# A change to a kernel

A Trainium2 kernel in raw Bass. Each change is traced through the code before it is run; then its result is given, and at the end why.

## The inputs

From the reference program:

~~~python
D_MODEL = 2048
BATCH = 1
SEQ = 256
DEPTH = 2
CHUNK = 64
D_MIX = D_MODEL
N_MIXERS = 4
GROUP_W = D_MIX // N_MIXERS
LRU_HEADS = 4
LRU_BLOCK = GROUP_W // LRU_HEADS
LRU_CONV = 4
LRU_C = 8.0
SCONV_W = 3
GLA_HEADS = 4
GLA_DK = GROUP_W // (2 * GLA_HEADS)
GLA_DV = GROUP_W // GLA_HEADS
GLA_RANK = 16
GLA_TAU = 16.0
ATT_HEADS = 4
ATT_HD = GROUP_W // ATT_HEADS
ATT_PREV_CHUNKS = 8
ATT_BAND = ATT_PREV_CHUNKS + 1
REL_CLIP = 256
N_GROUPS = 4
EXPERTS_PER_GROUP = 4
N_EXPERTS = N_GROUPS * EXPERTS_PER_GROUP
TOP_K = 2
D_EXPERT = D_MODEL // 4
LN_EPS = 1e-5
RMS_EPS = 1e-6
DN_ALPHA = (2 * DEPTH) ** 0.25
DN_BETA = (8 * DEPTH) ** -0.25
IN_SPLITS = (GROUP_W, GROUP_W,
             GROUP_W, GROUP_W, GROUP_W,
             GLA_HEADS * GLA_DK, GLA_HEADS * GLA_DK, GROUP_W, GROUP_W, GLA_RANK,
             GROUP_W, GROUP_W, GROUP_W)
D_IN = sum(IN_SPLITS)
SPLIT_POINTS = tuple(int(p) for p in np.cumsum(IN_SPLITS)[:-1])
~~~

The reference program's inputs, by name, type and shape:

~~~text
x: float32 [1, 256, 2048]
ln0_g: float32 [2048]
ln0_b: float32 [2048]
w_in: float32 [2, 2048, 5648]
conv_a_w: float32 [2, 4, 512]
conv_a_b: float32 [2, 512]
lru_wa: float32 [2, 4, 128, 128]
lru_ba: float32 [2, 512]
lru_wx: float32 [2, 4, 128, 128]
lru_bx: float32 [2, 512]
lru_lam: float32 [2, 512]
conv_b_w: float32 [2, 3, 512]
gla_wa2: float32 [2, 16, 256]
gla_ba2: float32 [2, 256]
gla_norm_w: float32 [2, 512]
att_rel_bias: float32 [2, 4, 513]
w_out: float32 [2, 2048, 2048]
ln1_g: float32 [2, 2048]
ln1_b: float32 [2, 2048]
w_rg: float32 [2, 2048, 4]
b_rg: float32 [2, 4]
w_re: float32 [2, 2048, 16]
b_re: float32 [2, 16]
w_gate: float32 [2, 16, 2048, 512]
w_up: float32 [2, 16, 2048, 512]
w_down: float32 [2, 16, 512, 2048]
ln2_g: float32 [2, 2048]
ln2_b: float32 [2, 2048]
~~~

## The kernel

This version passes the check below. Parts that the changes do not touch are left out, as marked.

~~~python
from contextlib import ExitStack
import itertools
import numpy as np
import concourse.bass as bass
from concourse import mybir
F32 = mybir.dt.float32
F32R = mybir.dt.float32r
I32 = mybir.dt.int32
U32 = mybir.dt.uint32
ALU = mybir.AluOpType
ACT = mybir.ActivationFunctionType
AX = mybir.AxisListType
P = 128
BLK = 32
# ... lines 15 to 17 left out
W_IN = [("cqk", 2560), ("ax", 0), ("cv", 3072), ("dq", 4112), ("dk", 4624), ("cg", 3584), ("dv", 5136),
# ... lines 19 to 23 left out
ROWS = {"conv_a_w": (0, 16), "conv_a_b": (16, 4), "lru_ba": (20, 4), "lru_bx": (24, 4), "lru_lam": (28, 4),
# ... lines 25 to 28 left out
        self.sem, self.per_layer = sem, per_layer
    def at(self, layer, k):
        return layer * self.per_layer + k
def trunk(nc, x, ln0_g, ln0_b, w_in, conv_a_w, conv_a_b, lru_wa, lru_ba, lru_wx, lru_bx, lru_lam, conv_b_w,
# ... lines 33 to 35 left out
    L, E = w_gate.shape[0], w_gate.shape[1]
# ... lines 37 to 40 left out
    CH = 64
    HEADS = 4
    G = w_rg.shape[2]
    NR = G + E
    NB_MAX = 2 * T // BLK + E
    N_IN = len(W_IN)
    N_OUT = D // 512
    NQ = 4 * (N_IN + N_OUT)
    UNITS = 6
# ... lines 50 to 57 stand in the diff
    LRU_C, TAU = 8.0, 16.0
    ctx = ExitStack()
    with ctx:
        def sb(name, shape, dt=F32):
            return ctx.enter_context(nc.sbuf_tensor(name, shape, dt))
        def semaphore(name):
            return ctx.enter_context(nc.semaphore(name))
        def signal(name, per_layer):
            return Signal(semaphore(name), per_layer)
        h = sb("h", [P, NT, D])
        room_at = (nc.sbuf_base + 31) // 32 * 32
# ... lines 69 to 75 stand in the diff
            return room[:, (96 + kib) * KB:(96 + kib) * KB + words]
        def unit(kib):
            return area(kib, 1024)
        def late(kib, words):
            return room[:, (64 + kib) * KB:(64 + kib) * KB + words]
        def blocks(ap, n):
            return ap.rearrange("p (b t) -> p b t", b=n)
# ... lines 83 to 86 left out
        w_lo = [part(f"w_lo_{i}", [P, 4, 512], ring_at + 8 * 1024 * i) for i in range(UNITS)]
# ... lines 88 to 91 left out
        c_qk, a_qT, b_c = unit(48), unit(48), unit(48)
# ... lines 93 to 95 left out
        a_PT = blocks(area(52, HEADS * 384), HEADS)
# ... lines 97 to 99 left out
        r_g, a_H = unit(60), area(62, 1024)
        r_x, a_kT, b_h = unit(66), unit(66), unit(66)
        r_w = area(70, 1024).rearrange("p (m h j) -> p m h j", m=2, h=HEADS)
        r_d = unit(70)
        c_keT = area(74, 512).rearrange("p (t c) -> p t c", t=NT)
        c_scT = blocks(unit(76), 8)
        a_P = blocks(area(74, HEADS * 384), HEADS)
# ... lines 107 to 121 left out
        marked, weighed = (area(51, 4 * BLK)[:, i * NT * BLK:(i + 1) * NT * BLK].rearrange("p (t s) -> p t s", t=NT)
                           for i in range(2))
        slot_weight = area(51, 4 * BLK + 1)[:, 4 * BLK:4 * BLK + 1]
        wide = area(74, D)
        hmid, sgate, hmT = area(82, P), area(82, 2 * P)[:, P:2 * P], area(87, 2 * P)[:, P:2 * P]
        hot = area(87, NT * BLK).rearrange("p (t s) -> p t s", t=NT)
# ... lines 128 to 134 stand in the diff
        sp = sb("sp", [P, 4, L * 4])
        lnc = sb("lnc", [P, 1 + 2 * L, 2, KD])
        fold = sb("fold", [P, 32])
        below = sb("below", [P, 4, 4])
        iota = sb("iota", [P, BLK])
        limits = sb("limits", [P, T // BLK - 1])
        slot_of = sb("slot_of", [P, 1])
        stats = sb("stats", [P, NT, 4, 6])
        mv = sb("mv", [P, NT, 2])
        rstd = sb("rstd", [P, NT, 2])
        sums, mean_neg, eps_col = sb("sums", [P, NT, 5]), sb("mean_neg", [P, NT]), sb("eps_col", [P, 1])
        nmax, rsum = sb("nmax", [P, 2, HEADS]), sb("rsum", [P, 2, HEADS])
        blast = sb("blast", [P, 8])
        br = sb("br", [P, NR])
# ... lines 149 to 166 left out
        tab = small(426, (3, 16))
# ... lines 168 to 174 left out
        norm_rows = sb("norm_rows", [P, 512])
        carry = sb("carry", [P, 1])
        tabi = sb("tabi", [P, 6, 16], I32)
        first_key = sb("first_key", [P, 16])
        ps = ctx.enter_context(nc.psum_tensor("ps", [P, 8, 512], F32))
# ... lines 180 to 183 left out
        def slot_words(u):
            at = SLOT_KIB[u % SLOTS]
# ... lines 186 to 190 left out
        w_loaded = [semaphore(f"w_loaded_{i}") for i in range(UNITS)]
        w_rounded, w_split, w_used = (signal(n, NQ) for n in ("w_rounded", "w_split", "w_used"))
# ... lines 193 to 195 left out
        mask_ready = signal("mask_ready", 1)
# ... lines 197 to 203 left out
        consts = semaphore("consts")
# ... lines 205 to 214 left out
        z_evac = signal("z_evac", 2 * (N_IN - 1))
        out_first, res_add = signal("out_first", 1), signal("res_add", 2 * N_OUT)
        att_scores, att_max, att_exp, att_prob = (signal(n, 1) for n in ("att_scores", "att_max", "att_exp", "att_prob"))
# ... lines 218 to 229 left out
        mix_rounded, mix_split = signal("mix_rounded", 4), signal("mix_split", 4)
# ... lines 231 to 241 left out
        hot_ready, xrow_done, xrow_ready, xT_done, xe_ready, gu_done, sg_ready, hm_ready, hmT_done, hmT_ready = (
            semaphore(n) for n in ("hot_ready", "xrow_done", "xrow_ready", "xT_done", "xe_ready", "gu_done",
                                   "sg_ready", "hm_ready", "hmT_done", "hmT_ready"))
        y_done, y_ready, place_ready, sc_done, added = (
            semaphore(n) for n in ("y_done", "y_ready", "place_ready", "sc_done", "added"))
        gu_quarter, y_half = [semaphore(f"gu_quarter_{i}") for i in range(3)], semaphore("y_half")
        block = ctx.enter_context(nc.Block())
        def expert_row(eng, row, e):
            lo, hi = {0: (1, T // BLK), 1: (0, 4096), 2: (0, E - 1), 3: (1, 4096), 4: (E, NB_MAX), 5: (E - 1, 4096)}[row]
# ... lines 251 to 253 left out
        def load_parameters(eng, l):
            for name, ap in (("conv_a_w", conv_a_w), ("conv_b_w", conv_b_w)):
                r0, n = ROWS[name]
                eng.dma_start(par_rows[l * NROWS + r0:l * NROWS + r0 + n, :],
                              ap[l].rearrange("k (b c) -> (k b) c", c=P)).then_inc(par_loaded, 16)
            for name, ap in (("conv_a_b", conv_a_b), ("lru_ba", lru_ba), ("lru_bx", lru_bx), ("lru_lam", lru_lam),
                             ("gla_ba2", gla_ba2), ("gla_norm_w", gla_norm_w)):
                r0, n = ROWS[name]
                eng.dma_start(par_rows[l * NROWS + r0:l * NROWS + r0 + n, :],
                              ap[l].rearrange("(b c) -> b c", c=P)).then_inc(par_loaded, 16)
        @block.sync
        def _(eng):
            def load_quarter(l, n):
                s, q = n // 4, n % 4
                if s < N_IN:
                    c0 = W_IN[s][1]
                    src = w_in[l, :, c0:c0 + 512].rearrange("(p k) n -> p k n", k=KD)[:, 4 * q:4 * q + 4, :]
                else:
                    c0, k0 = (s - N_IN) * 512, MIX_K[q]
                    src = w_out[l, :, c0:c0 + 512].rearrange("(k p) n -> p k n", p=P)[:, k0:k0 + 4, :]
                if n >= UNITS:
                    eng.wait_ge(w_used.sem, w_used.at(l, n - UNITS + 1))
                eng.dma_start(w_raw(n % UNITS), src).then_inc(w_loaded[n % UNITS], 16)
# ... lines 277 to 289 stand in the diff
                            src = ((ln1_g, ln1_b), (ln2_g, ln2_b))[v % 2][m][v // 2]
                            eng.dma_start(lnc[:, v + 1, m, :], src.rearrange("(p k) -> p k", k=KD)).then_inc(lnc_loaded, 16)
                    for m in range(1, L):
                        load_parameters(eng, m)
                eng.wait_ge(pads_ready, l + 1)
                for c in range(4):
                    eng.dma_start(c_wa2[32 * c:32 * c + RANK, :], gla_wa2[l]).then_inc(small_loaded.sem, 16)
# ... lines 297 to 300 left out
            def weights(w, l, e):
                if e < FIXED:
                    return w[l, e]
                return w.rearrange("l e a b -> (l e) a b")[bass.ds(l * E + expert_regs["number"], 1)
                                                           ].rearrange("o a b -> (o a) b")
            def load_unit(l, u):
                e, i = u // PER_E, u % PER_E
                if e == FIXED and i == 0:
                    eng.wait_ge(tab_ready.sem, tab_ready.at(l, 1))
                if e >= FIXED and i == 0:
                    expert_regs["number"] = expert_row(eng, 2, e)
                if u >= SLOTS:
                    if u == SLOTS:
                        eng.wait_ge(tab_first.sem, tab_first.at(l, 1))
                    if u == SLOTS or (u - SLOTS) % PER_E == 0:
                        expert_regs["last_block"] = expert_row(eng, 3, (u - SLOTS) // PER_E)
# ... lines 317 to 329 stand in the diff
                if i < 4:
                    for m, w in enumerate((w_gate, w_up)):
                        src = weights(w, l, e).rearrange("(p k) n -> p k n", k=KD)
                        eng.dma_start(unit_gu(u)[:, m], src[:, 4 * i:4 * i + 4, :]).then_inc(unit_loaded[u % SLOTS], 16)
                else:
                    src = weights(w_down, l, e).rearrange("(k p) n -> p k n", p=P)
# ... lines 336 to 338 left out
            def load_vectors(g, b):
                for m, v in enumerate((g, b)):
                    eng.dma_start(gb_in[:, m, :], v.rearrange("(o n) -> o n", o=1).to_broadcast([P, D])
# ... lines 342 to 347 left out
            for l in range(L):
                for m, w in enumerate((lru_wa, lru_wx)):
                    eng.dma_start(r_w[:, m, :, :], w[l].rearrange("h i j -> i h j")).then_inc(lru_loaded.sem, 16)
                for n in range(UNITS, 18):
                    load_quarter(l, n)
                eng.wait_ge(gsc_done.sem, gsc_done.at(l, 1))
                rb = att_rel_bias[l]
                src = bass.AP(tensor=rb.tensor, offset=rb.offset + P + 1,
                              ap=[[1, P], [att_rel_bias.shape[2], HEADS], [1, T]])
                eng.dma_start(blocks(a_H, HEADS), src).then_inc(bias_loaded.sem, 16)
                eng.wait_ge(rows_zero, 1)
                for i, v in enumerate((ln1_b, ln1_g)):
                    eng.dma_start(norm_rows[i:P:BLK, :], v[l].rearrange("(c n) -> c n", c=4)).then_inc(gb1_loaded.sem, 16)
                for n in range(18, 40):
                    load_quarter(l, n)
                    if n in AHEAD_OF:
                        load_unit(l, AHEAD_OF[n])
                eng.wait_ge(att_pT.sem, att_pT.at(l, 1))
                eng.dma_start(wr[:, :, 0:G], w_rg[l].rearrange("(p k) g -> p k g", k=KD)).then_inc(router_loaded.sem, 16)
                eng.dma_start(wr[:, :, G:NR], w_re[l].rearrange("(p k) g -> p k g", k=KD)).then_inc(router_loaded.sem, 16)
                eng.dma_start(br[:, 0:G], b_rg[l:l + 1].to_broadcast([P, G])).then_inc(router_loaded.sem, 16)
                eng.dma_start(br[:, G:NR], b_re[l:l + 1].to_broadcast([P, E])).then_inc(router_loaded.sem, 16)
                for n in range(40, NQ):
# ... lines 371 to 377 stand in the diff
                else:
                    eng.wait_ge(y_done, expert_row(eng, 3, E - 1))
                    load_vectors(ln2_g[l], ln2_b[l])
            eng.wait_ge(h_ready, NT * L + 1)
            eng.dma_start(out[0, 0:P, :], h[:, 0, :]).then_inc(stored, 16)
            for i in range(2):
                sl = slice(i * D // 2, (i + 1) * D // 2)
                eng.wait_ge(h_ready, NT * L + 2 + i)
                eng.dma_start(out[0, P:T, sl], h[:, 1, sl]).then_inc(stored, 16)
            eng.wait_ge(stored, 16 * 3)
        def var_count(n, t):
# ... lines 389 to 395 stand in the diff
            eng.memset(carry[:], 0.0)
            eng.memset(norm_rows[:], 0.0)
# ... lines 398 to 405 stand in the diff
                              pattern=[[1, P]], channel_multiplier=-1)
            eng.iota(iota[:], pattern=[[1, BLK]], base=0, channel_multiplier=0,
                     allow_small_or_imprecise_dtypes=True)
            eng.iota(limits[:], pattern=[[BLK, T // BLK - 1]], base=BLK, channel_multiplier=0,
                     allow_small_or_imprecise_dtypes=True)
            eng.iota(first_key[:], pattern=[[-1, 16]], base=15, channel_multiplier=0,
# ... lines 412 to 414 left out
            eng.affine_select(out=below[:], in_=below[:], compare_op=ALU.is_gt, fill=0.0, base=0,
                              pattern=[[1, 4], [-1, 4]], channel_multiplier=0)
            for e in range(FIXED):
                eng.memset(first_key[:, e:e + 1], 1000.0 * (FIXED - e))
            eng.affine_select(out=causal[:, CH:P], in_=causal[:, CH:P], compare_op=ALU.is_ge, fill=0.0, base=-CH,
                              pattern=[[0, CH]], channel_multiplier=1).then_inc(consts, 1)
# ... lines 421 to 426 left out
            for l in range(L):
# ... lines 428 to 430 left out
                eng.memset(blocks(a_H, HEADS)[0:CH, :, 0:CH], NEG).then_inc(mask_ready.sem, 1)
                eng.wait_ge(gb_in_loaded, 32 * (l + 1))
                eng.wait_ge(w_used.sem, w_used.at(l, 21))
# ... lines 434 to 439 left out
        def _(eng):
            def round_w(l, n):
                if n >= 4:
                    eng.wait_ge(w_used.sem, w_used.at(l, n - 3))
                eng.wait_ge(w_loaded[n % UNITS], 16 * (l * (NQ // UNITS) + n // UNITS + 1))
                eng.activation(w_hi[n % 4][:], w_raw(n % UNITS), ACT.Copy).then_inc(w_rounded.sem, 1)
# ... lines 446 to 448 left out
            def transposed(n, c, dst):
                eng.wait_ge(xnT_done, n // 2 * 8 + c + 1)
                for k in (2 * c, 2 * c + 1):
                    last = eng.activation(dst[:, k, :], ps[:, c, (k % 2) * T:(k % 2) * T + T], ACT.Identity,
                                          bias=lnc[:, n, 1, k:k + 1], scale=lnc[:, n, 0, k:k + 1])
# ... lines 454 to 487 left out
            for l in range(L):
# ... lines 489 to 491 left out
                def evacuate(s, dst, func=ACT.Copy, scale=1.0):
                    b = 2 * (s % 2)
                    eng.wait_ge(w_used.sem, w_used.at(l, 4 * s + 4))
# ... lines 495 to 503 left out
                eng.activation(c_t1, c_t1, ACT.Exp)
                eng.drain()
                eng.activation(c_t1, c_t1, ACT.Ln, bias=1.0).then_inc(la_ln.sem, 1)
                rounds(9, 10)
                if l == 0:
                    eng.wait_ge(sp_in, 1)
                    eng.activation(sp[:, 1, :], sp[:, 1, :], ACT.Exp).then_inc(sp_exp, 1)
                rounds(10, 11)
                eng.wait_ge(bc_ready.sem, bc_ready.at(l, 1))
                eng.activation(c_qd, c_bcum, ACT.Exp, scale=1.0 / TAU)
                eng.activation(c_ki, c_bcum, ACT.Exp, scale=-1.0 / TAU)
                eng.activation(c_ke, c_t1, ACT.Exp, scale=1.0 / TAU)
                eng.activation(blast[:], c_bcum.rearrange("p (n c) -> p n c", c=CH)[:, :, CH - 1], ACT.Exp,
# ... lines 517 to 526 left out
                for m, (dst, name) in enumerate(((r_r, "lru_ba"), (r_i, "lru_bx"))):
                    for b in range(4):
                        col = ROWS[name][0] + b
                        last = eng.activation(dst[:, b * T:b * T + T], banks(4 + 2 * m, 2)[:, b * T:b * T + T],
                                              ACT.Sigmoid, bias=par[:, l, col:col + 1])
# ... lines 532 to 534 left out
                evacuate(3, a_qT, scale=float(P) ** -0.5)
# ... lines 536 to 542 left out
                for b in range(4):
                    last = eng.activation(r_r[:, b * T:b * T + T], r_r[:, b * T:b * T + T], ACT.Exp,
# ... lines 545 to 548 left out
                evacuate(4, a_kT)
# ... lines 550 to 554 left out
                eng.wait_ge(ms_done.sem, ms_done.at(l, 1))
                eng.activation(c_rs, banks(6, 2), ACT.Identity, bias=RMS_EPS, scale=1.0 / P)
                eng.drain()
                eng.activation(c_rs, c_rs, ACT.Sqrt).then_inc(ms_sqrt.sem, 1)
                rounds(25, 28)
                evacuate(5, c_g, ACT.Silu)
# ... lines 561 to 569 stand in the diff
                evacuate(6, a_v)
                rounds(32, 34)
                eng.wait_ge(gla_done.sem, gla_done.at(l, 1))
                eng.wait_ge(att_pT.sem, att_pT.at(l, 1))
                eng.activation(a_PT, ps[:, 4:8, 0:384], ACT.Copy).then_inc(att_pTs.sem, 1)
                rounds(34, 36)
# ... lines 576 to 591 left out
                eng.wait_ge(w_used.sem, w_used.at(l, 4 * N_IN))
# ... lines 593 to 595 left out
                rounds(47, NQ)
# ... lines 597 to 617 left out
                eng.activation(ex, ex, ACT.Exp).then_inc(ex_ready.sem, 1)
# ... lines 619 to 624 left out
                with eng.Fori(0, nb) as j:
                    g = g0 + j
                    eng.wait_ge(gu_done, g + 1)
# ... lines 628 to 639 left out
                for t in range(NT):
# ... lines 641 to 643 left out
                    eng.activation(wide, h[:, t, :], ACT.Square, bias=mean_neg[:, t:t + 1], accum_out=sums[:, t, 4:5])
                    eng.drain()
                    eng.activation(rstd[:, t, 0:1], sums[:, t, 4:5], ACT.Sqrt, bias=eps_col[:], scale=1.0 / D
# ... lines 647 to 652 left out
        def _(eng):
            def turn(n, early):
                def part(c, t):
                    for k in (2 * c, 2 * c + 1):
                        o = (k % 2) * T + t * P
                        last = eng.transpose(ps[:, c, o:o + P], h[:, t, k:D:KD], ident[:])
# ... lines 659 to 667 left out
            def keep_busy(n, bank):
                for _ in range(n):
                    eng.matmul(ps[:, bank, 0:P], ones[:], ident[:], start=True, stop=True)
            def after_turn(n):
                eng.wait_ge(hT_act, 2 * n + 1)
                keep_busy(6, 0)
            eng.wait_ge(consts, 1)
            keep_busy(28, 0)
            turn(0, range(8))
            after_turn(0)
            for l in range(L):
                def project(s, first, end, between=None):
# ... lines 680 to 682 left out
                    for q in range(first, end):
# ... lines 684 to 686 left out
                        for ks, o in itertools.product(parts, range(2 if name in TOKEN_MAJOR else 4)):
                            if s == 0 and o == 0:
                                eng.wait_ge(hT_split.sem, hT_split.at(l, q + 2 if q else ks[0] // 2 + 1))
                            for k in ks:
                                kk = 4 * q + k
                                hi, lo = w_hi[n % 4][:, k, :], w_lo[n % UNITS][:, k, :]
# ... lines 693 to 703 left out
                        last.then_inc(w_used.sem, 1)
                project(0, 0, 4)
                if l == 0:
                    eng.wait_ge(par_loaded, 16 * 8 * L)
                    eng.transpose(ps[:, 6, 0:L * NROWS], par_rows[0:L * NROWS, :], ident[0:L * NROWS, 0:L * NROWS]
                                  ).then_inc(par_T, 1)
                eng.wait_ge(small_loaded.sem, small_loaded.at(l, 80))
                for k in range(KD):
                    c = 32 * (k % 4)
                    last = eng.matmul(ps[c:c + 32, 4, 0:T], c_wca[:, k, :], hT[:, k, :], start=(k < 4), stop=(k >= KD - 4),
                                      tile_position=(0, c))
# ... lines 715 to 723 left out
                for b in range(2):
                    for t in range(NT):
                        last = eng.transpose(ps[:, 6, t * 256 + b * P:t * 256 + b * P + P],
                                             c_ke[:, b * T + t * P:b * T + t * P + P], ident[:])
                last.then_inc(ke_T.sem, 1)
                for par_ in range(2):
                    for b in range(2):
                        r0 = par_ * 64
                        for t in range(NT):
                            c0 = b * T + t * P
                            last = eng.matmul(ps[:, 4 + par_, (b * NT + t) * P:(b * NT + t) * P + P],
                                              c_ki[r0:r0 + 64, c0:c0 + P], c_qd[r0:r0 + 64, c0:c0 + P],
# ... lines 736 to 751 left out
                vv = blocks(c_v, NT)
                for n in range(3):
                    r0 = (n % 2) * CH
                    for b in range(2):
                        last = eng.matmul(ps[:, 4 + n, b * 256:b * 256 + 256],
                                          c_keT[r0:r0 + CH, n // 2, b * P:b * P + P],
                                          vv[r0:r0 + CH, n // 2, b * 256:b * 256 + 256], start=True, stop=True)
# ... lines 759 to 761 left out
                def gla_head(hd):
                    b, r0 = hd // 2, (hd % 2) * 64
                    for t in range(NT):
                        c0 = b * T + t * P
                        eng.matmul(ps[:, 4 + hd % 2, c0:c0 + P], vv[:, t, hd * P:hd * P + P],
                                   c_scT[:, (hd % 2) * 4 + b * NT + t, :], start=True, stop=False)
                        for n in (2 * t, 2 * t + 1):
                            if n:
                                o0 = b * T + n * CH
                                last = eng.matmul(ps[:, 4 + hd % 2, o0:o0 + CH], c_state[r0:r0 + 64, n - 1, b, :],
                                                  c_qd[r0:r0 + 64, b * T + n * CH:b * T + n * CH + CH],
# ... lines 773 to 775 left out
                gla_head(0)
                project(5, 1, 2, {(1, 1): lambda: gla_head(1)})
                gla_head(2)
                project(5, 2, 3, {(2, 1): lambda: gla_head(3).then_inc(go_done.sem, 1)})
                eng.wait_ge(sq_ready.sem, sq_ready.at(l, 1))
                for b in range(2):
                    last = eng.matmul(ps[:, 6 + b, :], ones[:], c_sq[:, b * 512:b * 512 + 512], start=True, stop=True)
# ... lines 783 to 799 stand in the diff
                for hd in range(HEADS):
                    for c in range(3):
                        last = eng.transpose(ps[:, 4 + hd, c * P:c * P + P], a_P[:, hd, c * P:c * P + P], ident[:])
                last.then_inc(att_pT.sem, 1)
                project(8, 0, 2)
                eng.wait_ge(att_pTs.sem, att_pTs.at(l, 1))
                eng.wait_ge(z_evac.sem, z_evac.at(l, 14))
                v = blocks(a_v, NT)
                for hd in range(HEADS):
                    o = ps[:, 4 + hd // 2, (hd % 2) * T:(hd % 2) * T + T]
                    eng.matmul(o, v[:, 0, hd * P:hd * P + P], a_PT[:, hd, 0:T], start=True, stop=False)
                    last = eng.matmul(o[:, P:T], v[:, 1, hd * P:hd * P + P], a_PT[:, hd, T:384], start=False, stop=True)
# ... lines 812 to 815 left out
                def turn_half(t):
                    eng.wait_ge(xn_ready[t], 2 * l + 2)
                    for b in range(4):
                        for k in range(4):
                            last = eng.transpose(ps[:, 4 - 4 * t + b, k * P:k * P + P], h[:, t, 4 * b + k:D:KD], ident[:])
                        last.then_inc(half_turned.sem, 1)
                def router(t):
                    eng.wait_ge(hr_act.sem, hr_act.at(l, 4 + 2 * t))
                    if t:
                        eng.wait_ge(hr_dve.sem, hr_dve.at(l, 2))
                    for k in range(KD):
                        c = 32 * (k % 4)
# ... lines 828 to 833 stand in the diff
                for c in range(N_OUT):
                    s = N_IN + c
                    b = 2 * (s % 2)
                    if c == 0:
                        eng.wait_ge(z_evac.sem, z_evac.at(l, 2 * (N_IN - 1)))
                    elif c >= 2:
                        eng.wait_ge(res_add.sem, res_add.at(l, 2 * (c - 2) + 2))
                    def half(q, t):
# ... lines 842 to 844 left out
                        for k in range(4):
                            hi, lo = w_hi[n % 4][:, k, :], w_lo[n % UNITS][:, k, :]
# ... lines 847 to 850 left out
                    if c < N_OUT - 1:
                        for q in range(4):
                            if c == 0:
                                eng.wait_ge(mix_split.sem, mix_split.at(l, q + 1))
                            elif c == 1 and q == 0:
                                eng.wait_ge(mixb_ready.sem, mixb_ready.at(l, 2))
                            half(q, 0)
                            half(q, 1).then_inc(w_used.sem, 1)
                    else:
# ... lines 860 to 862 left out
                        for q in range(4):
                            if q == 3:
                                turn_half(0)
                            half(q, 1).then_inc(w_used.sem, 1)
                    if c == 1:
                        eng.wait_ge(wr_ready.sem, wr_ready.at(l, 1))
                        eng.matmul(ps[:, 7, 0:NR], ones[:], wb_sum[:, 0:NR], start=True, stop=True).then_inc(wb_done.sem, 1)
                eng.wait_ge(fold_ready, 1)
                router(0)
                turn_half(1)
# ... lines 873 to 880 stand in the diff
                eng.wait_ge(m_ready.sem, m_ready.at(l, 1))
                eng.matmul(ps[:, 1, 0:32], before[:], M[:, 2], start=True, stop=False)
                eng.matmul(ps[:, 1, 16:32], ones[:], M[:, 2, 0, :], start=False, stop=False)
                eng.matmul(ps[:, 1, 32:48], ones[:], M[:, 2, 0, :], start=False, stop=False)
                eng.matmul(ps[:, 1, 32:48], ones[:], M[:, 2, 1, :], start=False, stop=True).then_inc(ranks_done.sem, 1)
                spread_gain(1).then_inc(gain_spread.sem, 1)
                def gather(ready, count, done):
                    eng.wait_ge(ready, count)
                    for t in range(NT):
                        for c in range(4):
                            r0 = BLK * c
                            last = eng.matmul(ps[r0:r0 + BLK, 3, :], hot[:, t, :],
                                              h_k[:, t, 4 * c:4 * c + 4, :],
                                              start=(t == 0), stop=(t == NT - 1), tile_position=(0, r0))
                    last.then_inc(done, 1)
                def turn_rows(ready, count, done):
                    eng.wait_ge(ready, count)
                    for q in range(4):
                        last = eng.transpose(ps[:, 3, q * P:q * P + P], xrow[:, q * P:q * P + P], ident[:])
                    last.then_inc(done, 1)
                def scatter_rows(bank, c, t):
                    r0 = BLK * c
                    for i, y in enumerate((y_hi, y_lo)):
                        last = eng.matmul(ps[:, bank, :], place[r0:r0 + BLK, t * P:t * P + P], y[r0:r0 + BLK, :],
                                          start=(i == 0), stop=(i == 1), tile_position=(r0, 0))
                    return last
                def scatter(g, t):
# ... lines 908 to 910 left out
                    for c in range(4):
                        r0 = BLK * c
                        eng.wait_ge(added, g * 8 + 4 * t + c + 13)
                        scatter_rows(4 + c, c, t).then_inc(sc_done, 1)
                def place_block(g):
                    eng.wait_ge(weighed_ready, g + 1)
                    for t in range(NT):
                        for c in range(4):
                            r0 = BLK * c
                            last = eng.matmul(ps[r0:r0 + BLK, 1, P + t * P:P + t * P + P], marked[:, t, :], ident[:],
                                              start=True, stop=True, tile_position=(0, r0))
                    for t in range(NT):
                        for c in range(4):
                            r0 = BLK * c
                            last = eng.matmul(ps[r0:r0 + BLK, 1, P + T:P + T + 1], weighed[:, t, :], ones[:, 0:1],
                                              start=(t == 0), stop=(t == 1), tile_position=(0, r0))
                    last.then_inc(place_done, 1)
                def expert_block(g, first_unit):
                    def loaded(u):
                        per_layer = len(range(u % SLOTS, PER_E * E, SLOTS))
                        eng.wait_ge(unit_loaded[u % SLOTS], 32 * (per_layer * l + u // SLOTS + 1))
                    eng.wait_ge(xe_ready, g + 1)
                    for i in range(4):
                        u = first_unit + i
                        loaded(u)
                        for k in range(4):
                            x0 = (4 * k + i) * BLK
                            for c in range(4):
                                r0 = BLK * c
                                last = eng.matmul(ps[r0:r0 + BLK, 0, 0:2 * P], xe[:, x0:x0 + BLK],
                                                  unit_gu(u)[:, :, k, c * P:c * P + P],
                                                  start=(i == 0 and k == 0), stop=(i == 3 and k == 3), tile_position=(0, r0))
                        if i < 3:
                            last.then_inc(gu_quarter[i], 1)
                    last.then_inc(gu_done, 1)
# ... lines 946 to 948 left out
                    eng.transpose(ps[:, 1, 0:P], hmid, ident[:]).then_inc(hmT_done, 1)
                    turn_rows(xrow_ready, g + 1, xT_done)
                    eng.wait_ge(hmT_ready, g + 1)
                    for f in range(KF):
# ... lines 953 to 955 left out
                        for c in range(4):
                            r0 = BLK * c
                            last = eng.matmul(ps[r0:r0 + BLK, 2, :], hmT[:, BLK * f:BLK * f + BLK],
                                              unit_down(u)[:, f % 2, c * 512:c * 512 + 512],
                                              start=(f == 0), stop=(f == KF - 1), tile_position=(0, r0))
                        if f == 1:
                            last.then_inc(y_half, 1)
# ... lines 963 to 970 left out
                for e in range(E):
                    if e == FIXED:
                        eng.wait_ge(tab_ready.sem, tab_ready.at(l, 1))
                    n, g1 = expert_row(eng, 0, e), expert_row(eng, 1, e)
                    with eng.Fori(0, n) as j:
                        expert_block(g1 + j, PER_E * e)
                eng.wait_ge(place_ready, g0 + nb + l + 1)
                eng.wait_ge(y_rest, g0 + nb + 1)
                for t in range(NT):
                    for c in range(4):
                        r0 = BLK * c
# ... lines 982 to 984 left out
                if l + 1 < L:
                    eng.wait_ge(last_added.sem, last_added.at(l, 4 * NT))
                    keep_busy(4, 0)
# ... lines 988 to 990 left out
        def _(eng):
            def tt(o, a, b, op):
                return eng.tensor_tensor(o, a, b, op)
            def ts(o, a, s1, s2, op0, op1=None):
                return eng.tensor_scalar(o, a, s1, s2, op0, op1) if op1 is not None else eng.tensor_scalar(o, a, s1, None, op0)
            def split_w(l, n):
                eng.wait_ge(w_rounded.sem, w_rounded.at(l, n + 1))
                tt(w_lo[n % UNITS][:], w_raw(n % UNITS), w_hi[n % 4][:].bitcast(F32), ALU.subtract
# ... lines 999 to 1076 left out
            eng.tensor_reduce(fold[:], ident[:].rearrange("p (c n) -> p n c", c=4), AX.X, ALU.add).then_inc(fold_ready, 1)
# ... lines 1078 to 1080 left out
            eng.tensor_reduce(slot_of[:], t32[:, 0].rearrange("p t e -> p (t e)"), AX.X, ALU.add)
            for l in range(L):
# ... lines 1083 to 1113 left out
                tt(c_t1.rearrange("p (n c) -> p n c", c=CH), bc3[:, :, CH - 1:CH].to_broadcast([P, 8, CH]), bc3,
# ... lines 1115 to 1123 left out
                u, xin = blocks(r_u, 4), blocks(r_x, 4)
# ... lines 1125 to 1137 left out
                mask = causal[:].bitcast(U32).rearrange("p (o t) -> p o t", o=1).to_broadcast([P, 4, P])
# ... lines 1139 to 1189 left out
                eng.wait_ge(z_evac.sem, z_evac.at(l, 12))
                eng.wait_ge(rs_done.sem, rs_done.at(l, 1))
                eng.wait_ge(h_ready, (l + 1) * NT)
                for b in range(4):
                    last = eng.scalar_tensor_tensor(mixT[:, 8 + b, :], c_rs[:, bank_order(b) * T:bank_order(b) * T + T],
                                                    column("gla_norm_w", b),
# ... lines 1196 to 1203 stand in the diff
                eng.drain()
                for hd in range(HEADS):
                    ts(a_P[:, hd, 0:P], a_P[:, hd, 0:P], rsum[:, 0, hd:hd + 1], None, ALU.mult)
                    last = ts(a_P[:, hd, P:384], a_P[:, hd, P:384], rsum[:, 1, hd:hd + 1], None, ALU.mult)
                last.then_inc(att_prob.sem, 1)
                splits(32, 37)
# ... lines 1210 to 1212 left out
                def rest_mix(n, k):
                    eng.wait_ge(mix_rounded.sem, mix_rounded.at(l, n))
                    tt(mix_lo[k][:], mixT[:, k:k + 4, :], mix_hi[k][:].bitcast(F32), ALU.subtract
                       ).then_inc(mix_split.sem, 1)
# ... lines 1217 to 1225 left out
                cv, pp = blocks(b_cv, 4), blocks(b_p, 4)
# ... lines 1227 to 1236 left out
                eng.wait_ge(w_used.sem, w_used.at(l, 4 * N_IN))
# ... lines 1238 to 1243 left out
                def residual(c, t):
                    sl = h[:, t, c * 512:c * 512 + 512]
                    eng.scalar_tensor_tensor(sl, sl, ALPHA, ps[:, 2 * ((N_IN + c) % 2) + t, :], ALU.mult, ALU.add
# ... lines 1247 to 1249 left out
                for c in range(N_OUT - 1):
                    splits(49 + 4 * c, min(51 + 4 * c, NQ))
                    eng.wait_ge(w_used.sem, w_used.at(l, 4 * (N_IN + c) + 4))
                    residual(c, 0)
                    splits(51 + 4 * c, min(52 + 4 * c, NQ))
                    residual(c, 1)
                    splits(52 + 4 * c, min(53 + 4 * c, NQ))
                    if c == 0:
# ... lines 1258 to 1260 left out
                        gain, shift_ = (lnc[:, 2 * l + 1, i, :].rearrange("p (k o) -> p k o", o=1).to_broadcast([P, KD, 32])
# ... lines 1262 to 1265 left out
                        eng.tensor_reduce(wb_sum, wb.rearrange("p k n -> p n k"), AX.X, ALU.add).then_inc(wr_ready.sem, 1)
                    elif c == 2:
# ... lines 1268 to 1273 left out
                eng.wait_ge(w_used.sem, w_used.at(l, NQ))
# ... lines 1275 to 1283 left out
                tt(lg.rearrange("p t r e -> p t (r e)"), ps[:, 5, 0:NT * NR].rearrange("p (t n) -> p t n", t=NT),
                   br[:].rearrange("p (o n) -> p o n", o=1).to_broadcast([P, NT, NR]), ALU.add)
# ... lines 1286 to 1288 left out
                others = rows4.rearrange("p r (o j) -> p r o j", o=1).to_broadcast(pairs)
                own = rows4.rearrange("p r (i o) -> p r i o", o=1).to_broadcast(pairs)
# ... lines 1291 to 1294 left out
                tt(equal_, equal_, below[:].rearrange("p (o i) j -> p o i j", o=1).to_broadcast(pairs), ALU.mult)
# ... lines 1296 to 1298 left out
                eng.tensor_reduce(rank.rearrange("p t r i -> p (t r) i"), above_, AX.X, ALU.add)
# ... lines 1300 to 1302 left out
                group = sel[:, :, 0, :].rearrange("p t (g o) -> p t g o", o=1).to_broadcast([P, NT, G, 4])
# ... lines 1304 to 1307 left out
                eng.tensor_reduce(top_1, lg, AX.X, ALU.max)
                eng.drain()
                tt(gap, picks[1], picks[0], ALU.subtract)
                tt(ex[:, :, 0:4], lg[:, :, 0, :], top_1[:, :, 0, :].to_broadcast([P, NT, 4]), ALU.subtract)
# ... lines 1312 to 1314 left out
                eng.tensor_reduce(ex[:, :, 4:5], gap.rearrange("p t g e -> p t (g e)"), AX.X, ALU.add).then_inc(ex_in.sem, 1)
                eng.wait_ge(ranks_done.sem, ranks_done.at(l, 1))
                counts = ps[:, 1, 0:NT * 16].rearrange("p (t e) -> p t e", t=NT)
                tt(hot, iota[:].rearrange("p (o s) -> p o s", o=1).to_broadcast([P, NT, BLK]),
                   counts[:, :, 0:1].to_broadcast([P, NT, BLK]), ALU.is_equal)
                eng.drain()
                tt(hot, hot, M[:, 2, :, 0:1].to_broadcast([P, NT, BLK]), ALU.mult).then_inc(first_hot.sem, 1)
                tt(over, ps[:, 1, 32:48].rearrange("p (e o) -> p e o", o=1).to_broadcast([P, 16, T // BLK - 1]),
                   limits[:].rearrange("p (o n) -> p o n", o=1).to_broadcast([P, 16, T // BLK - 1]), ALU.is_gt)
                eng.drain()
                eng.tensor_reduce(tab[:, 0, :], over, AX.X, ALU.add)
                eng.drain()
                eng.scalar_tensor_tensor(key, tab[:, 0, :], 16.0, first_key[:], ALU.mult, ALU.add)
                ts(tab[:, 0, :], tab[:, 0, :], 1.0, None, ALU.add)
                eng.drain()
                eng.tensor_reduce(total[:, 0, :], tab[:, 0, :], AX.X, ALU.add)
                eng.tensor_copy(tab[:, 1, 0:1], carry[:])
                tt(tab[:, 1, 1:2], tab[:, 0, 0:1], carry[:], ALU.add)
                eng.drain()
                eng.tensor_copy(tabi[:, 0:2, 0:FIXED], tab[:, 0:2, 0:FIXED])
                tt(tabi[:, 3, 0:FIXED], tab[:, 0, 0:FIXED], tab[:, 1, 0:FIXED], ALU.add)
                eng.tensor_copy(tabi[:, 4, 0:1], total[:, 0, :])
                eng.scalar_tensor_tensor(tabi[:, 5, 0:1], total[:, 0, :], 1.0, carry[:], ALU.subtract, ALU.add
                                         ).then_inc(tab_first.sem, 1)
                tt(sorted_by, key.rearrange("p (o n) -> p o n", o=1).to_broadcast([P, 16, 16]),
                   key.rearrange("p (e o) -> p e o", o=1).to_broadcast([P, 16, 16]), ALU.is_gt)
                eng.drain()
                tt(sorted_blocks, sorted_by, tab[:, 0:1, :].to_broadcast([P, 16, 16]), ALU.mult)
                eng.wait_ge(gb1_loaded.sem, gb1_loaded.at(l, 32))
                eng.tensor_copy(y_hi[:], norm_rows[:])
                eng.drain()
                tt(y_lo[:], norm_rows[:], y_hi[:].bitcast(F32), ALU.subtract)
                def take_rows(done, count):
                    g_, b_ = (lnc[:, 2 * l + 1, i, :].rearrange("p (c q o) -> p q c o", q=4, o=1).to_broadcast([P, 4, 4, BLK])
# ... lines 1349 to 1355 left out
                eng.tensor_reduce(tab[:, 1, :], sorted_blocks, AX.X, ALU.add)
                eng.drain()
                eng.scalar_tensor_tensor(pos, tab[:, 1:2, :].to_broadcast([P, NT, 16]), float(BLK), counts, ALU.mult, ALU.add)
# ... lines 1359 to 1361 left out
                tt(t32, M[:, 0:2], pos.rearrange("p (o t) e -> p o t e", o=1).to_broadcast([P, 2, NT, 16]), ALU.mult)
                ts(tab[:, 1, :], tab[:, 1, :], carry[:], None, ALU.add)
                eng.drain()
                eng.tensor_reduce(pos12, t32, AX.X, ALU.add)
                eng.drain()
                def slots(iota_):
                    return tt(hot_2, iota_.rearrange("p (o u s) -> p o u s", o=1, u=1).to_broadcast([P, 2, NT, BLK]),
                              pos12.to_broadcast([P, 2, NT, BLK]), ALU.is_equal)
# ... lines 1370 to 1379 left out
                def weigh():
# ... lines 1381 to 1384 left out
                    tt(hot_2, hot_2, wts.to_broadcast([P, 2, NT, BLK]), ALU.mult)
# ... lines 1386 to 1391 left out
                eng.tensor_reduce(gval, ex[:, :, 0:4], AX.X, ALU.add)
# ... lines 1393 to 1411 left out
                ts(place[:], slot_of[:].to_broadcast([P, T]), 0.0, None, ALU.is_equal).then_inc(place_ready, 1)
                eng.wait_ge(tab_first.sem, tab_first.at(l, 1))
                g0, nb = expert_row(eng, 1, 0), expert_row(eng, 4, 0)
                tt(carry[:], carry[:], total[:, 0, :], ALU.add)
                eng.tensor_reduce(expert_at, sorted_by, AX.X, ALU.add)
                eng.tensor_copy(tab[:, 2, :], iota[:, 0:16])
                eng.drain()
                tt(sorted_by, expert_at.rearrange("p (o n) -> p o n", o=1).to_broadcast([P, 16, 16]),
                   iota[:, 0:16].rearrange("p (e o) -> p e o", o=1).to_broadcast([P, 16, 16]), ALU.is_equal)
                eng.drain()
                hidden(g0)
                for r0, r1 in ((0, 2), (2, 3)):
                    n = r1 - r0
                    tt(table_by[:, 0:n], tab[:, r0:r1].rearrange("p r (o e) -> p r o e", o=1).to_broadcast([P, n, 16, 16]),
                       sorted_by.rearrange("p (o n) e -> p o n e", o=1).to_broadcast([P, n, 16, 16]), ALU.mult)
                    eng.drain()
                    eng.tensor_reduce(tabf[:, r0:r1], table_by[:, 0:n], AX.X, ALU.add)
                    eng.drain()
                eng.tensor_copy(tabi[:, 0:3, FIXED:], tabf[:, :, FIXED:])
                tt(tabi[:, 3, FIXED:], tabf[:, 0, FIXED:], tabf[:, 1, FIXED:], ALU.add).then_inc(tab_ready.sem, 1)
# ... lines 1432 to 1494 left out
~~~

## The check

Each version is built for the chip and then run in the instruction-level simulator with its race detector on. The run must end, and the outputs must be finite and agree with the reference within bounds. A version can fail by a data race, a semaphore race, a deadlock, NaN or inf, wrong values, a read of memory that it has not written, or a refusal by the build. The simulator fills memory that was never written with NaN and refuses most reads of bytes that still belong to an earlier tile.

## Change 1, to the kernel above

~~~diff
--- before.py
+++ after.py
@@ -50,8 +50,8 @@
     AHEAD = 3
     SLOTS = 10
     PER_E = 6
-    FIXED = 2
-    AHEAD_OF = {24: 0, 44: 1, 54: 2, 57: 3}
+    FIXED = 3
+    AHEAD_OF = {24: 0, 44: 1, 54: 5, 57: 4}
     assert NQ % UNITS == 0 and T == 256 and D == 2048 and F == 512
     ALPHA = float((2 * L) ** 0.25)
     LN_EPS, RMS_EPS = 1e-5, 1e-6
@@ -69,7 +69,7 @@
         room = sb("room", [P, 184 * KB])
         spare = sb("spare", [P, 16 * KB])
         ring_at, arena_at = room_at, room_at + 96 * 1024
-        SLOT_KIB = (None, 64, 80, 112, 0, 16, 128, 32, 48, 96)
+        SLOT_KIB = (None, 64, 16, 0, 112, 80, 128, 32, 48, 96)
         def part(name, shape, at):
             return nc.alloc_sbuf_tensor_at(name, shape, F32R, offset=at)
         def area(kib, words):
@@ -128,7 +128,7 @@
         block_iota = area(87, 3 * BLK)[:, 2 * BLK:3 * BLK]
         place_iota = area(87, 4 * BLK)[:, 3 * BLK:4 * BLK]
         par_rows = area(60, P)
-        ident, ones, before, anti = sb("ident", [P, P]), sb("ones", [P, P]), sb("before", [P, P]), sb("anti", [P, P])
+        ident, ones, before = sb("ident", [P, P]), sb("ones", [P, P]), sb("before", [P, P])
         causal = sb("causal", [P, P])
         par = sb("par", [P, L, NROWS])
         cs, csn = sb("cs", [P, L, 4]), sb("csn", [P, L, 4])
@@ -277,13 +277,11 @@
             def load_entry(l):
                 if l:
                     last_block = expert_row(eng, 3, E - 1)
-                    eng.wait_ge(y_half, last_block)
-                for n in range(2):
+                    eng.wait_ge(gu_done, last_block)
+                for n in range(UNITS):
                     load_quarter(l, n)
                 if l:
                     eng.wait_ge(y_done, last_block)
-                for n in range(2, UNITS):
-                    load_quarter(l, n)
                 if l == 0:
                     for v in range(2 * L):
                         for m in range(2):
@@ -317,13 +315,13 @@
                     eng.wait_ge((*gu_quarter, gu_done, y_half, y_done)[(u - SLOTS) % PER_E], expert_regs["last_block"])
                 elif u == 1:
                     eng.wait_ge(lru_done.sem, lru_done.at(l, 1))
+                elif u == 5:
+                    eng.wait_ge(mix_split.sem, mix_split.at(l, 4))
+                elif u == 4:
+                    eng.wait_ge(w_used.sem, w_used.at(l, 4 * N_IN))
+                elif u == 3:
+                    eng.wait_ge(w_used.sem, w_used.at(l, NQ - 4))
                 elif u == 2:
-                    eng.wait_ge(mix_split.sem, mix_split.at(l, 4))
-                elif u == 3:
-                    eng.wait_ge(w_used.sem, w_used.at(l, 4 * N_IN))
-                elif u == 4:
-                    eng.wait_ge(w_used.sem, w_used.at(l, NQ - 4))
-                elif u == 5:
                     eng.wait_ge(w_used.sem, w_used.at(l, NQ - 2))
                 elif u == 7:
                     eng.wait_ge(w_used.sem, w_used.at(l, NQ))
@@ -371,7 +369,7 @@
                     load_quarter(l, n)
                     if n in AHEAD_OF:
                         load_unit(l, AHEAD_OF[n])
-                for u in range(4, PER_E * E):
+                for u in (3, 2, *range(6, PER_E * E)):
                     load_unit(l, u)
                 if l + 1 < L:
                     load_entry(l + 1)
@@ -389,7 +387,7 @@
             return NT * ((n + 1) // 2) + t + 1
         @block.gpsimd
         def _(eng):
-            for t in (ident, before, anti):
+            for t in (ident, before):
                 eng.memset(t[:], 0.0)
             eng.memset(causal[:], 1.0)
             eng.memset(ones[:], 1.0)
@@ -398,8 +396,6 @@
             eng.drain()
             eng.affine_select(out=ident[:], in_=ident[:], compare_op=ALU.not_equal, fill=1.0, base=0,
                               pattern=[[-1, P]], channel_multiplier=1)
-            eng.affine_select(out=anti[:], in_=anti[:], compare_op=ALU.not_equal, fill=1.0, base=-(P - 1),
-                              pattern=[[1, P]], channel_multiplier=1)
             eng.affine_select(out=before[:], in_=before[:], compare_op=ALU.is_ge, fill=1.0, base=0,
                               pattern=[[-1, P]], channel_multiplier=1)
             eng.affine_select(out=causal[:], in_=causal[:], compare_op=ALU.is_ge, fill=0.0, base=0,
@@ -561,9 +557,9 @@
                 rounds(28, 30)
                 eng.wait_ge(att_max.sem, att_max.at(l, 1))
                 for hd in range(HEADS):
-                    eng.activation(a_P[:, hd, 0:P], ps[:, 4 + hd, 0:P], ACT.Exp, bias=nmax[:, 0, hd:hd + 1],
+                    eng.activation(a_P[:, hd, 0:P], a_P[:, hd, 0:P], ACT.Exp, bias=nmax[:, 0, hd:hd + 1],
                                    accum_out=rsum[:, 0, hd:hd + 1])
-                    last = eng.activation(a_P[:, hd, P:384], ps[:, 4 + hd, P:384], ACT.Exp, bias=nmax[:, 1, hd:hd + 1],
+                    last = eng.activation(a_P[:, hd, P:384], a_P[:, hd, P:384], ACT.Exp, bias=nmax[:, 1, hd:hd + 1],
                                           accum_out=rsum[:, 1, hd:hd + 1])
                 last.then_inc(att_exp.sem, 1)
                 rounds(30, 32)
@@ -783,17 +779,15 @@
                 last.then_inc(ms_done.sem, 1)
                 project(5, 3, 4)
                 project(6, 0, 4)
-                eng.wait_ge(mask_ready.sem, mask_ready.at(l, 1))
                 eng.wait_ge(rs_done.sem, rs_done.at(l, 1))
                 eng.wait_ge(z_evac.sem, z_evac.at(l, 10))
-                qT, kT, band = blocks(a_qT, 4), blocks(a_kT, 4), blocks(a_H, 4)
+                qT, kT = blocks(a_qT, 4), blocks(a_kT, 4)
                 for hd in range(HEADS):
                     for t in range(NT):
                         for sbk in range(t + 1):
                             o = ps[:, 4 + hd, (t + sbk) * P:(t + sbk) * P + P]
-                            eng.matmul(o, qT[:, hd, t * P:t * P + P], kT[:, hd, sbk * P:sbk * P + P], start=True, stop=False)
-                            last = eng.matmul(o, band[:, hd, (t - sbk) * P:(t - sbk) * P + P], anti[:],
-                                              start=False, stop=True)
+                            last = eng.matmul(o, qT[:, hd, t * P:t * P + P], kT[:, hd, sbk * P:sbk * P + P],
+                                              start=True, stop=True)
                 last.then_inc(att_scores.sem, 1)
                 project(7, 0, 4)
                 eng.wait_ge(att_prob.sem, att_prob.at(l, 1))
@@ -828,6 +822,7 @@
                         last = eng.matmul(ps[c:c + 32, 4, t * P:t * P + P], wr[:, k, :], hT_r[:, k, t * P:t * P + P],
                                           start=(k < 4), stop=(k >= KD - 4), tile_position=(0, c))
                     last.then_inc(lgp_done.sem, 1)
+                    keep_busy(4, 7)
                     eng.wait_ge(lgp_ready.sem, lgp_ready.at(l, t + 1))
                     return eng.matmul(ps[:, 5, t * NR:t * NR + NR], lgp[:, t * P:t * P + P], fold[:, 0:NR],
                                       start=True, stop=True)
@@ -873,8 +868,8 @@
                 router(1).then_inc(logits_done.sem, 1)
                 def spread_gain(c):
                     r0 = BLK * c
-                    return eng.matmul(ps[:, 4 + c, :], ident[r0:r0 + BLK, r0 + 1:r0 + 2].to_broadcast([BLK, P]),
-                                      norm_rows[r0:r0 + BLK, :], start=True, stop=True, tile_position=(r0, 0))
+                    return eng.matmul(ps[:, 4 + c, :], ident[:, r0 + 1:r0 + 2].to_broadcast([P, P]), norm_rows[:],
+                                      start=True, stop=True)
                 eng.wait_ge(gb1_loaded.sem, gb1_loaded.at(l, 32))
                 for c in (2, 3, 0):
                     spread_gain(c)
@@ -1196,8 +1191,13 @@
                                                     c_g[:, b * T:b * T + T], ALU.mult, ALU.mult)
                 last.then_inc(gla_done.sem, 1)
                 eng.wait_ge(att_scores.sem, att_scores.at(l, 1))
-                eng.tensor_reduce(nmax[:, 0, :], ps[:, 4:8, 0:P], AX.X, ALU.max, negate=True)
-                eng.tensor_reduce(nmax[:, 1, :], ps[:, 4:8, P:384], AX.X, ALU.max, negate=True).then_inc(att_max.sem, 1)
+                eng.wait_ge(mask_ready.sem, mask_ready.at(l, 1))
+                band = blocks(a_H, HEADS)
+                tt(a_P[:, :, 0:P], ps[:, 4:8, 0:P], band[:, :, P - 1::-1], ALU.add)
+                tt(a_P[:, :, P:384], ps[:, 4:8, P:384], band[:, :, ::-1], ALU.add)
+                eng.drain()
+                eng.tensor_reduce(nmax[:, 0, :], a_P[:, :, 0:P], AX.X, ALU.max, negate=True)
+                eng.tensor_reduce(nmax[:, 1, :], a_P[:, :, P:384], AX.X, ALU.max, negate=True).then_inc(att_max.sem, 1)
                 splits(30, 32)
                 eng.wait_ge(att_exp.sem, att_exp.at(l, 1))
                 eng.reciprocal(rsum[:], rsum[:])
~~~

### Trace

1. The diff in order.
 - `FIXED` 2→3, `AHEAD_OF` 54→unit 5 and 57→unit 4.
 - `SLOT_KIB` entries 2 to 5 become 16, 0, 112, 80.
 - `anti` loses its allocation, memset and select.
 - `load_entry` loads all six quarters after `gu_done`, with `y_done` waited for afterwards.
 - `load_unit` waits are renumbered for units 2 to 5, and the tail order is 3, 2, 6 onward.
 - ACT's Exp reads `a_P` instead of PSUM banks 4 to 7.
 - PE drops the band matmuls and the `mask_ready` wait.
 - `router` gains `keep_busy(4, 7)`.
 - `spread_gain` uses all 128 rows.
 - DVE adds the band into `a_P` and takes maxima there.

2. Slots. The old units 2, 3, 4, 5 sat at 80, 112, 0, 16 KiB; the new units 5, 4, 3, 2 sit at 80, 112, 0, 16. Each wait moved with its address: `mix_split` guards 80, `w_used` at `4 * N_IN` guards 112, `NQ - 4` guards 0, and `NQ - 2` guards 16. Queue order is 0, 1, 5, 4, 3, 2, 6, so every unit is still loaded once. The semaphore is per slot, `unit_loaded[u % SLOTS]`, so the order among different slots does not disturb the counts.

3. `load_entry`. The last expert has units 90 to 95 in slots 0 to 5. Slots 2 and 3 (16 and 0 KiB) hold gate/up units 92 and 93, read only up to `gu_done`. `w_lo` covers 0 to 48 KiB; the remainder is slot 7 at 32 KiB, last used by unit 87 of expert 14. Down units 94 and 95 sit at 112 and 80 KiB. `gu_done` therefore covers the raw quarters at those addresses. The body of `w_raw` is left out, so its address is not fixed by printed lines.

4. Does the reversed band carry the same numbers? The old term was `band[127-n, x+m]`. The load has steps 1 in partition and 1 in column, so entry (p, j) depends on p+j, and (127-n)+(x+m) equals m+(x+127-n). For columns 0:128, `P - 1::-1` gives 127-n. For columns 128:384, q=0 reads 255, q=127 reads 128, q=128 reads 127 and q=255 reads 0. These match x=128 and then x=0. The NEG block at p<64, j<64 is symmetric, so its place is the same. Each add has one PSUM input and one SBUF input, which the Trainium skill's PSUM page allows for VectorE.

5. Ordering of `a_P`. It covers 74 to 80 KiB, over `c_keT` and `c_scT`. Their PE readers are issued before the score matmuls, and the Trainium skill's TensorE page says matmuls complete in program order, so `att_scores` covers them. DVE waits for `mask_ready` itself. A drain stands between add and max; `att_max` carries the result to ACT; PE rewrites banks 4 to 7 only after `att_prob`. The ordering shown closes.

6. `keep_busy(4, 7)`. `turn_half(0)` fills banks 4 to 7; `router(0)` waits for `hr_act` 4, the evacuation counter of that half. `turn_half(1)` uses banks 0 to 3. `spread_gain(3)` reaches bank 7 later on the same engine. Nothing printed reads bank 7 in between.

7. `spread_gain`. Column r0+1 of `ident` is one only in row r0+1. `norm_rows` was zeroed whole, so the other 127 rows add finite zeros. The product is the same row.

8. `FIXED = 3`. `first_key` becomes 3000, 2000, 1000 for experts 0, 1, 2. Other keys stay near 16·7+15 = 127, so the fixed experts still sort first. The static weight path covers units 0 to 17, and the `tab_ready` wait moves to expert 3.

9. The tables for fixed experts: who writes the third start? The printed run is contiguous:
 `eng.tensor_copy(tab[:, 1, 0:1], carry[:])`
 `tt(tab[:, 1, 1:2], tab[:, 0, 0:1], carry[:], ALU.add)`
 then `eng.tensor_copy(tabi[:, 0:2, 0:FIXED], tab[:, 0:2, 0:FIXED])`.
 With `FIXED` 2 the copy takes starts 0 and 1, both just written. With 3 it also takes `tab[:, 1, 2]`. No line between writes that word. The full-row write, `eng.tensor_reduce(tab[:, 1, :], sorted_blocks, ...)`, comes later.

10. Does a later line repair `tabi[:, 1, 2]`? The last writes go to `tabi[:, 0:3, FIXED:]` and `tabi[:, 3, FIXED:]`, which start at 3. Entry 2 stays as first copied. `tabi[:, 3, 2]` is also made from the same unwritten start. The true start is carry plus the blocks of experts 0 and 1, at least carry + 2, since one is added to each count.

11. Who uses it? PE runs `n, g1 = expert_row(eng, 0, e), expert_row(eng, 1, e)` and `expert_block(g1 + j, ...)`. For e=0 in layer 0, g1=0; for e=1, g1 = the count of expert 0; for e=2, g1 is whatever the word held. `expert_block` waits `xe_ready` at g+1, `xT_done` is fed through `xrow_ready` at g+1, and `hmT_ready` at g+1. SP at u=22 reads row 3 of expert (22-10)//6 = 2 for its slot-release waits.

12. What does the word hold? `tab = small(426, (3, 16))`; the body of `small` is left out, so layer 0 may give stale floats of an overlaid buffer or unwritten bytes. If `tab` is not overlaid, layer 1 begins with layer 0's row, which lacks layer 0's whole block count held in `carry`. Conversion of a small float gives a start near 0, below the true one. With g near 0 and at least two blocks done, `xe_ready` ≥ 1 already holds, and PE reads `xe` and rewrites bank 0 while the other engines still work on the block. That is an unordered access. A large value would instead make the wait unreachable, and unwritten bytes would be a flagged read of unwritten memory.

13. Weighing. The attention move, the slot permutation and the gain spread close on printed lines. The start of expert 2 is missing in every layer on every schedule, so a pass is not expected. Which symptom comes first depends on the old content of one word: a low value passes waits early and the race detector meets PE against the writers of `xe` or the readers of its PSUM output. That is the likeliest forecast; a hang or a flagged read of unwritten memory are the alternatives.

Verdict before the run: it fails with a data race (chance of passing: 5 in 100).

### Result

The version read memory that it had not written, or went out of bounds.

~~~text
RuntimeError: Attempt to read data for sbuf tensor room (id: 7) accessed memory that's potentially conflicting with
  - mix_lo_8_65 (line 74, 
~~~

## Trying a fix

Steps 9 and 12 found this fault. The failed read through `room` meets bytes of `mix_lo_8_65`, allocated at line 74 in `part`; the rest is cut. Likely `tab[:, 1, 2]` overlays them. `FIXED = 3` needs a third start, supplied before the `tabi` copy.

~~~diff
--- before.py
+++ after.py
@@ -1332,4 +1332,6 @@
                 tt(tab[:, 1, 1:2], tab[:, 0, 0:1], carry[:], ALU.add)
                 eng.drain()
+                tt(tab[:, 1, 2:3], tab[:, 0, 1:2], tab[:, 1, 1:2], ALU.add)
+                eng.drain()
                 eng.tensor_copy(tabi[:, 0:2, 0:FIXED], tab[:, 0:2, 0:FIXED])
                 tt(tabi[:, 3, 0:FIXED], tab[:, 0, 0:FIXED], tab[:, 1, 0:FIXED], ALU.add)
~~~

The third start becomes carry plus the blocks of experts 0 and 1. The added drain orders its input, and the existing drain orders it before the copy and the sum for `tabi[:, 3, 2]`. No semaphore count or space changes. The remaining risk is a second fault hidden by the early stop, in the moved slots, the attention band or `load_entry`, or an unprinted place that still assumes two fixed experts. Chance of passing: 85 in 100.

The patched version passed the check.

The pass bears out the missing third start: writing `tab[:, 1, 2]` is enough for the check, though the patched version was not run on a chip. The message names bytes of `mix_lo_8_65`, and the added write of this one word removes the refusal, so the word lies on those bytes as the try supposed; the layout itself rests on the left-out body of `small` and cannot be recomputed here. The patch cures the fault. The try names the two drains the wrong way round. As the diff stands, the existing drain comes before the new add and orders its input `tab[:, 1, 1]`; the added drain orders the third start before the copy and the sum for `tabi[:, 3, 2]`. No part of the change is given up.

## Why change 1 failed

The check's text decides the case: it refuses a read of bytes that still belong to an earlier tile. With two fixed experts, the copy stopped at the second start, so every word it read had just been written.

A chip, not run, would be harmed by the code's own logic. Leftover bytes would become expert 2's start for PE, and they would enter the row on which SP waits before it reloads slots.

The trace in hindsight. Steps 9 and 10 found the missing start. Steps 12 and 13 went wrong in what follows from it. Step 12 treats stale floats of an overlaid buffer as a value that reaches PE, although the check refuses that read. Step 13 then ranks a data race first, and the words "a low value passes waits early" in step 13 assume that the copy into `tabi` delivers a value at all.

For bytes that still belong to an earlier tile, the check's text already excluded that. In layer 0 nothing has written `tab[:, 1, 2]` as a start, so the word is either never written or left by another buffer. The first is refused, and so is the second where the bytes still belong to a tensor other than `room`, such as `mix_lo_8`; both are then met at the `tensor_copy`, before PE or SP can use the start. The body of `small` is not printed, but the message names bytes of `mix_lo_8_65`, so it was the second. Step 12's case of layer 0's own row could arise only in layer 1, after that first read.

Steps 9 and 10 decide the case and hold. The patched version changes nothing but the third start and its drain, and it passes, so no second fault was hidden from the check.

To carry over. When a constant that bounds a slice copy is raised, count the lines that fill the slice one element at a time. If an element has no writer and its bytes belong to an earlier tile or were never written, forecast the failure in this check at the copy that first reads it. If the same tile was the last to write the word, the read is allowed and the old value does its harm at a later user.
